# A change to a kernel

A Trainium2 kernel in raw Bass. Each change is traced through the code before it is run; then its result is given, and at the end why.

## The inputs

From the reference program:

~~~python
D_MODEL = 1024
BATCH = 1
SEQ = 1024
DEPTH = 1
DEC_BATCH = 8
DEC_SEQ = 4
PAST_LEN = 1024
PAGE_SIZE = 128
POOL_WIDTH = D_MODEL // 2
POOL_WINDOWS = (2, 4, 8, 16)
POOL_GROUP = POOL_WIDTH // len(POOL_WINDOWS)
POOL_HIST = max(POOL_WINDOWS) - 1
ATTN_WIDTH = D_MODEL - POOL_WIDTH
HEAD_DIM = 64
N_HEADS = ATTN_WIDTH // HEAD_DIM
IDX_HEADS = 4
IDX_DIM = 64
TOPK_MAX = 256
Q_BLOCK = 128
D_FF = 4 * D_MODEL
NORM_EPS = 1e-6
NEG_INF = -1e30
IN_SPLITS = (POOL_WIDTH, ATTN_WIDTH, ATTN_WIDTH, ATTN_WIDTH,
             IDX_HEADS * IDX_DIM, IDX_DIM, IDX_HEADS)
IN_WIDTH = sum(IN_SPLITS)
kernel_name = 'hymba_pool_dsa_hybrid_step'
_drawn_inputs = setup_inputs
def setup_inputs(seed: int = 0) -> dict:
    key = jax.random.key(seed)
    ks = jax.random.split(key, 20)
    n_pages = PAST_LEN // PAGE_SIZE
    n_used = DEC_BATCH * n_pages
    n_pool = (n_used * 5) // 4
    f32 = jnp.float32
    nrm = lambda k, s, sc=1.0: jax.random.normal(k, s, f32) * sc
    page_table = jax.random.permutation(ks[7], n_pool)[:n_used].reshape(DEC_BATCH, n_pages).astype(jnp.int32)
    return {
        'x_prompt': nrm(ks[0], (BATCH, SEQ, D_MODEL)),
        'x_sample': nrm(ks[1], (DEC_BATCH, DEC_SEQ, D_MODEL)),
        'cache_k': nrm(ks[2], (DEPTH, n_pool, PAGE_SIZE, N_HEADS, HEAD_DIM)),
        'cache_v': nrm(ks[3], (DEPTH, n_pool, PAGE_SIZE, N_HEADS, HEAD_DIM)),
        'cache_kidx': nrm(ks[4], (DEPTH, n_pool, PAGE_SIZE, IDX_DIM)),
        'state_pool': nrm(ks[5], (DEPTH, DEC_BATCH, POOL_HIST, POOL_WIDTH)),
        'page_table': page_table,
        'ln1': 1.0 + nrm(ks[8], (DEPTH, D_MODEL), 0.1),
        'w_in': nrm(ks[9], (DEPTH, D_MODEL, IN_WIDTH), D_MODEL ** -0.5),
        'w_pool': nrm(ks[10], (DEPTH, len(POOL_WINDOWS), POOL_GROUP, POOL_GROUP), POOL_GROUP ** -0.5),
        'pool_scale': 1.0 + nrm(ks[11], (DEPTH, POOL_WIDTH), 0.1),
        'w_out': nrm(ks[12], (DEPTH, D_MODEL, D_MODEL), D_MODEL ** -0.5),
        'ln2': 1.0 + nrm(ks[13], (DEPTH, D_MODEL), 0.1),
        'w_ff1': nrm(ks[14], (DEPTH, D_MODEL, D_FF), D_MODEL ** -0.5),
        'w_ff2': nrm(ks[15], (DEPTH, D_FF, D_MODEL), D_FF ** -0.5),
        'ln_f': 1.0 + nrm(ks[16], (D_MODEL,), 0.1),
    }
def setup_inputs(seed=0):
    import zlib
    import numpy as np
    out = dict(_drawn_inputs(seed))
    spreads = {}
    factors = {}
    for name, (base, spread) in spreads.items():
        noise = np.random.default_rng([zlib.crc32(name.encode()), seed]).standard_normal(out[name].shape)
        drawn = base * np.exp(spread * noise) if base else spread * noise
        out[name] = __import__('jax').numpy.asarray(drawn.astype(out[name].dtype))
    for name, factor in factors.items():
        out[name] = (out[name] * factor).astype(out[name].dtype)
    return out
~~~

## The kernel

This version passes the check below. Parts that the changes do not touch are left out, as marked.

~~~python
import concourse.bass as bass
from concourse import mybir
from contextlib import ExitStack
def hymba_pool_dsa_step(nc, x_prompt, x_sample, cache_k, cache_v, cache_kidx, state_pool, page_table,
                        ln1, w_in, w_pool, pool_scale, w_out, ln2, w_ff1, w_ff2, ln_f,
                        y_prompt, y_sample, k_prompt, v_prompt, kidx_prompt, pool_prompt,
                        k_sample, v_sample, kidx_sample, pool_sample):
    F = mybir.dt.float32
    R = mybir.dt.float32r
    I = mybir.dt.int32
    BF = mybir.dt.bfloat16
    U8 = mybir.dt.uint8
    ALU = mybir.AluOpType
    ACT = mybir.ActivationFunctionType
    P = 128
    NP, D = x_prompt.shape[1], x_prompt.shape[2]
    NB, TS = x_sample.shape[0], x_sample.shape[1]
    NS = NB * TS
    T = NP + NS
# ... lines 20 to 22 left out
    NPG = page_table.shape[1]
    NPOOL = cache_k.shape[1]
# ... lines 25 to 29 left out
    DFF = w_ff1.shape[2]
    EPS = 1e-6
    NEG = -1e30
    TOPK = min(256, NP // 4)
    NT = NP // P + 1
# ... lines 35 to 37 left out
    TT = [(0, 3), (3, 6), (6, 9)]
    rows = [P] * (NT - 1) + [NS]
    SK = NPG * PAGE + NS
    G = 2
# ... lines 42 to 58 left out
    FG = 4
    NG = DFF // (FG * P)
# ... lines 61 to 81 left out
    with ctx:
# ... lines 83 to 88 left out
        A_V = A_K + C4 * T * 4
# ... lines 90 to 115 left out
        XB = QB * P * 4
        xblk = [at(f"xblk{i}", A_K + i * T * 4 if i < C4 else A_V + (i - C4) * XB, [P, QB, P], F) for i in range(C4 + 1)]
        xslot = [m if m < C4 else m - C4 + 1 if m < KC - 1 else C4 for m in range(KC)]
        sqacc = at("sqacc", A_V + 2 * XB, [P, T], F)
# ... lines 120 to 200 left out
        pages = sm("pages", [1, NB * NPG], I)
        ssq = sm("ssq", [P, NT])
        nrm = sm("nrm", [P, 5, NT])
# ... lines 204 to 207 left out
        ones = at("ones", small[0], [P, P], F)
        rep_r = at("rep_r", small[0], [NS, G, P], R)
        rep = sm("rep", [NS, G, P])
# ... lines 211 to 237 left out
        bank = [ctx.enter_context(nc.psum_tensor(f"bank{b}", [P, 512], F)) for b in range(8)]
        plan, uses = {}, [0] * 8
        def take(name, b):
            plan[name] = (b, uses[b])
            uses[b] += 1
        for i in range(3):
            for k in range(KC):
                take(("xT", 1, i, k), 4 + k % 4)
        take("hist", 6)
        def plan_proj(n):
            for g in range(3):
                take(("proj", n, g), 3 * (n % 2) + g)
        def plan_rows(n):
            for i in range(3):
                take(("rows", n, i), 6 + i % 2)
        head_tiles = [(0, 0), (1, 0), (0, 1), (0, 2), (1, 1), (1, 2)]
        for q, (n, g) in enumerate(head_tiles):
            take(("proj", n, g), q % 4)
        plan_proj(2)
        plan_rows(N_KI)
        for b in range(NB):
            take(("kidxT", b), 3 + b % 2)
        for i in range(3):
            take(("ssc", i), i)
        scored = []
        for pair in range(0, len(ranked), 2):
            for h in range(IH):
                for j in ranked[pair:pair + 2]:
                    for hf, c in enumerate(range(0, P * (j + 1), 512)):
                        take(("score", j, h, hf), 5 + len(scored) % 3)
# ... lines 268 to 270 left out
        for i in range(3):
            take(("ssum", i), 3 + i % 2)
        take("utail", 7)
# ... lines 274 to 277 left out
        for c in range(C4):
            for g in range(3):
                take(("pool", c, g), 3 * (c % 2) + g)
# ... lines 281 to 286 left out
        for u, (j, c) in enumerate(units):
            for hf in range(n_half(j)):
                for e in range(2):
                    take(("qk", 2 * u + e, hf), 2 * (chunks % 2) + e)
                chunks += 1
        turns = 0
        for i, (j, h) in enumerate(heads):
            for hf in range(n_half(j)):
                take(("pT", i, hf), 4 + turns % 2)
                turns += 1
        for q in range(NU // 2):
            take(("o", q), 6 + q % 2)
        def on_act(i, hf):
            return hf == 0 or i % 2 == 0
        KM = C4
        k_tiles = [(m, g) if g < 3 else None for m in range(KM) for g in range(4)]
        v_tiles = [(m, g) for m in range(KM, KC) for g in range(3)]
        v_upto = [min(G * NPG, (8 * t + 12) // 5) for t in range(len(v_tiles))]
        for g in range(G):
            for p in range(NPG):
                for j in range(BG):
                    take(("kT", g, p, j), 3 + (BG * p + j) % 3)
            for i in range(3):
                take(("sqk", g, i), i)
        for t in range(3 * KM):
            take(("proj", N_OUT + t // 3, t % 3), 6 + t % 2)
        for g in range(G):
            for i in range(3):
                take(("spT", g, i), 3 + i)
            take(("so", g), 7 - g)
            take(("soT", g), 7 - g)
        for m in range(KM, KC):
            for g in range(3):
                take(("proj", N_OUT + m, g), 3 * (m % 2) + g)
        take(("hs", 0), 7)
        take(("hs", 1), 7)
        take(("smp", 0), 6)
        take(("smp", 1), 7)
        take("smpT", 6)
        take(("R", 0), 7)
        take(("R", 1), 7)
        take(("hs", 2), 6)
        take(("R", 2), 7)
# ... lines 330 to 334 left out
        LB = 2 + FPS * (NG - 1)
# ... lines 336 to 341 left out
        for g in range(2):
            take(("ssqy", g), 7)
            for t in range(*TT[g]):
                for i in range(2):
                    take(("yT", t, i), 4 + (2 * t + i) % 3)
        for name, b in (((6, 0), 4), ((7, 0), 5), ((8, 0), 6), ((6, 1), 0), ((7, 1), 1), ((8, 1), 2)):
            take(("yT",) + name, b)
        take(("ssqy", 2), 7)
# ... lines 350 to 429 left out
        def begin(pe, name):
            b, u = plan[name]
            if u:
                pe.wait_ge(free[b], u)
            return bank[b]
# ... lines 435 to 456 left out
        def _(sp):
            def x_rows(t):
                src = xp[t] if t < NT - 1 else xs_d
                sp.dma_start(xrow[0:rows[t], t, :], src).then_inc(s_x[t], 16)
# ... lines 461 to 467 left out
            sp.dma_start(g2[:, :], ln2[0].rearrange("(k p) -> p k", p=P), allow_slow_non_contiguous=True).then_inc(s_const, 16)
            sp.dma_start(pscale[:, :], pool_scale[0].rearrange("(k p) -> p k", p=P),
                         allow_slow_non_contiguous=True).then_inc(s_const, 16)
# ... lines 471 to 477 stand in the diff
                    w_load(sp, 2)
                for p in range(NPG):
                    pages_in(kidx_rows[:, b, p, :], cki, b, p, s_kl[b])
# ... lines 481 to 490 left out
            def unit_load(i):
                src, g, p = (ck, cv)[i // (G * NPG)], i // NPG % G, i % NPG
# ... lines 493 to 496 left out
                if PS <= i < PS + G * NPG:
                    wait_full(sp, ("kT", (i - PS) // NPG, (i - PS) % NPG, BG - 1))
                elif i >= PS:
                    sp.wait_ge(s_pv, i - PS + 1 - G * NPG)
# ... lines 501 to 516 left out
            for i in range(2 * G * NPG):
# ... lines 518 to 531 left out
            sp.wait_ge(s_pv, G * NPG)
            sp.dma_start(w_att[:, :, :], wout[:, C4:KC, :]).then_inc(s_watt, 16)
            sp.dma_start(lnfc[:, :], ln_f.rearrange("(k p) -> p k", p=P), allow_slow_non_contiguous=True).then_inc(s_lf, 16)
            def down_load(s, i, n0, back):
                n = n0 + i
                sp.wait_ge(s_wlo, n - 1 + 8 * back)
                dst = w_raw[n % 2][:, :].rearrange("p (k n) -> p k n", k=FG)
# ... lines 539 to 545 stand in the diff
                    down_load(r, i, N_FF + 2 * FG, r)
            for i in range(FG):
                down_load(NG - 1, i, N_FF + FG + 8 * (NG - 1), 0)
            for t in range(NT):
# ... lines 550 to 554 left out
        def _(pool):
# ... lines 556 to 586 left out
            for g in range(G):
# ... lines 588 to 591 left out
            pool.wait_ge(s_rep, G * H)
# ... lines 593 to 661 left out
            def pool_part(c, i):
# ... lines 663 to 682 left out
                else:
                    did(nc.gpsimd.tensor_tensor(cur[:, 16:32], cur[:, 16:32], rcnt[:, c, :], ALU.mult))
# ... lines 685 to 696 left out
            def spread(q):
                j, half = q // 2, q % 2
                pool.wait_ge(s_rd, q + 1)
                if q >= 2:
                    wait_full(pool, ("o", q - 2))
                nc.gpsimd.tensor_copy(rdenb[:, q % 2, :, :],
                                      rden[:, j % 2, 4 * half:4 * half + 4].unsqueeze(2).broadcast_to([P, 4, DH])).then_inc(s_rb, 1)
# ... lines 704 to 709 left out
            def mask_sum(j):
                v, r, n = rows_of(j)
                pool.wait_ge(s_mrk, j - ranked[0])
                nc.gpsimd.tensor_tensor(cum[0:r, 0:n], cum[0:r, 0:n], flag[0:r, 0:n], ALU.add).then_inc(s_msum, 1)
                pool.wait_ge(s_msum, j - ranked[0])
                dst = v if j < QB else smask_r[0:r, 0:n]
# ... lines 716 to 724 stand in the diff
            pool.wait_ge(s_nm, H * QB // 2)
            nc.gpsimd.memset(zq[:, :, :, :, :], 0.0).then_inc(s_zq, 1)
            pool.wait_ge(s_zq, 1)
# ... lines 728 to 737 left out
            nc.gpsimd.memset(ones[:, :], 1.0).then_inc(s_one, 1)
# ... lines 739 to 761 left out
            def step_split(n0, r, prev_down, base_):
# ... lines 763 to 765 left out
                    else:
                        last = up_last(i - 2, r, base_)
                    ff_split(block_no(n0 + i, r), last)
                for i in range(FG):
# ... lines 770 to 776 stand in the diff
            for i in range(FG):
                n = n0 + i
                pool.wait_ge(s_w[n % 2], 16 * (n // 2 + 1))
                nc.gpsimd.tensor_tensor(wl_hi[i][:, :], w_raw[n % 2][:, :], zero_w, ALU.add).then_inc(s_whi, 1)
# ... lines 781 to 786 left out
        def _(act):
            act.dma_start(pages[0:1, :], page_table.rearrange("b p -> (b p)").rearrange("(a n) -> a n", a=1)).then_inc(s_page, 16)
# ... lines 789 to 791 left out
            def squares(i):
                a, b_ = TT[i]
                for t in range(a, b_):
# ... lines 795 to 797 left out
                    nc.scalar.activation(sqjunk[t % 2][0:rows[t], :], xrow[0:rows[t], t, :], ACT.Square,
                                         accum_out=ssq[0:rows[t], t:t + 1]).then_inc(s_sq, 1)
                act.wait_ge(s_ms, i + 1)
                nc.scalar.activation(nrm[:, 1, a:b_], nrm[:, 0, a:b_], ACT.Sqrt).then_inc(s_rt, 1)
# ... lines 802 to 809 left out
            def root(name, g):
                c = slice(*TT[g])
                wait_evac(act, name)
                nc.scalar.activation(nrm[:, 1, c], nrm[:, 0, c], ACT.Sqrt).then_inc(s_rt, 1)
# ... lines 814 to 820 left out
            def rows_out(n, dst, i):
                a, b_ = TB[i]
                b = plan[("rows", n, i)][0]
                if i < 2:
                    evac(("rows", n, i), dst[:, a:b_, :], bank[b][:, :].rearrange("p (t n) -> p t n", n=P))
                else:
                    evac(("rows", n, i), dst[0:NS, NT - 1, :], bank[b][0:NS, 0:P])
# ... lines 828 to 858 left out
            for i, (a, b_) in enumerate(TB):
                name = ("rows", N_KI, i)
# ... lines 861 to 864 left out
            for i in range(3):
                wait_evac(act, ("rows", N_KI, i))
# ... lines 867 to 925 left out
            def k_rows_store(c):
                for i in range(3):
                    wait_evac(act, ("rows", N_K + c, i))
# ... lines 929 to 932 left out
            for c in range(C4):
# ... lines 934 to 937 left out
                else:
                    if c >= 2:
                        wait_full(act, ("rows", N_V + c - 2, 2))
                    proj_count(N_V + c, vchunk[:, c % 2, :], vrow[:, :, P * (c - 1):P * c])
            act.wait_ge(s_pooled, C4)
            for c in range(C4):
                if c == 0:
                    proj_count(N_K, kT[:, 0, :], vrow[:, :, P * (C4 - 1):P * C4])
                    for i in range(3):
                        wait_evac(act, ("rows", N_V + C4 - 1, i))
# ... lines 948 to 1015 left out
            def h_out(m, g):
                n, (t0, w) = N_OUT + m, TG[g]
                evac(("proj", n, g), acc[:, m, t0:t0 + w], bank[plan[("proj", n, g)][0]][:, 0:w])
# ... lines 1019 to 1023 left out
            page_out(0)
            h_out(*k_tiles[0])
            for i in range(G * NPG):
                if i + 1 < G * NPG:
# ... lines 1028 to 1035 stand in the diff
                    name = ("spT", g, i)
                    if i < 2:
                        evac(name, sprobT[:, g, 4 * i:4 * i + 4, :], bank[plan[name][0]][:, :].rearrange("p (t n) -> p t n", n=P))
                    else:
# ... lines 1040 to 1051 left out
            def h_square(x):
# ... lines 1053 to 1055 left out
                if m == 0:
                    dst = sqacc[:, t0:t0 + w]
# ... lines 1058 to 1063 left out
            def h_block(m, g):
                h_out(m, g)
# ... lines 1066 to 1075 left out
            for t, (m, g) in enumerate(v_tiles):
# ... lines 1077 to 1083 left out
                if m == KC - 1 and g == 1:
                    root(("hs", 0), 0)
                    soT_out(1)
            root(("hs", 1), 1)
# ... lines 1088 to 1092 left out
            root(("hs", 2), 2)
# ... lines 1094 to 1103 left out
                        t0, w = TG[g]
                        act.wait_ge(s_fs, q0 + q + 3 * FG * r)
                        nc.scalar.activation(hid_hi[slot][:, i, t0:t0 + w], relu[:, (q - 1) % 3, 0:w],
                                             ACT.Copy).then_inc(s_fh, 1)
# ... lines 1108 to 1114 stand in the diff
                ff_high(0, 6 * FG, 2 + FPS, 2 * r2)
            act.wait_ge(*down_done(2 + FPS * (NG - 2), 0))
            ff_high((NG - 1) % 2, 3 * FG * (NG - 1), 2 + FPS * (NG - 2), 0)
            act.wait_ge(s_lf, 16)
            def y_out(t):
# ... lines 1120 to 1123 left out
                nc.scalar.activation(dst, ps[0:rows[t], :], ACT.Identity, scale=nrm[0:rows[t], 4, t:t + 1]).then_inc(freeof(name), 1)
# ... lines 1125 to 1139 left out
            for t in range(*TT[2]):
# ... lines 1141 to 1147 left out
        def _(dve):
# ... lines 1149 to 1153 left out
            def newton(c):
                dve.wait_ge(s_rt, nms[0])
                step_rs(nc.vector.reciprocal(nrm[:, 2, c], nrm[:, 1, c]))
                step_rs(nc.vector.tensor_tensor(nrm[:, 3, c], nrm[:, 2, c], nrm[:, 2, c], ALU.mult))
                step_rs(nc.vector.tensor_tensor(nrm[:, 3, c], nrm[:, 3, c], nrm[:, 0, c], ALU.mult))
                step_rs(nc.vector.tensor_scalar(nrm[:, 3, c], nrm[:, 3, c], -0.5, 1.5, ALU.mult, ALU.add))
                step_rs(nc.vector.tensor_tensor(nrm[:, 4, c], nrm[:, 3, c], nrm[:, 2, c], ALU.mult))
            def stats(i):
                c = slice(*TT[i])
                dve.wait_ge(s_sq, TT[i][1])
                nc.vector.tensor_scalar(nrm[:, 0, c], ssq[:, c], 1.0 / D, EPS, ALU.mult, ALU.add).then_inc(s_ms, 1)
# ... lines 1165 to 1167 left out
            def scale(i):
                for t in range(*TT[i]):
                    v = xrow[0:rows[t], t, :]
                    nc.vector.tensor_scalar(v, v, nrm[0:rows[t], 4, t:t + 1], None, ALU.mult).then_inc(s_xsc, 1)
            def low(i):
                t0, w = TG[i]
                for k in range(KC):
                    name = ("xT", 1, i, k)
                    dve.wait_ge(s_hi, i * KC + k + 1)
                    nc.vector.scalar_tensor_tensor(xn_lo[:, k, t0:t0 + w], bank[plan[name][0]][:, 0:w], g1[:, k:k + 1],
                                                   xn_hi[:, k, t0:t0 + w].bitcast(F), ALU.mult,
                                                   ALU.subtract).then_inc(freeof(name), 1)
# ... lines 1180 to 1190 stand in the diff
            scale(0)
            stats(1)
            low(0)
            scale(1)
# ... lines 1195 to 1199 left out
            for c in range(C4):
                nc.vector.tensor_scalar(rcnt[:, c, :], count16[:, :], float(2 << c), 1.0 / (2 << c),
                                        ALU.min, ALU.mult).then_inc(s_rc, 1)
# ... lines 1203 to 1206 left out
            for c in range(C4):
                nc.vector.tensor_scalar(pscale[:, c:c + 1], pscale[:, c:c + 1], 1.0 / (2 << c), None, ALU.mult).then_inc(s_psc, 1)
# ... lines 1209 to 1217 left out
            for i in range(3):
                wait_evac(dve, ("rows", N_KI, i))
# ... lines 1220 to 1224 left out
            def sample_relu():
                dve.wait_ge(s_ws, IH * 16)
                for i in range(3):
# ... lines 1228 to 1233 left out
                    nc.vector.tensor_scalar(dst, src, 0.0, ws[:, 0:1], ALU.max, ALU.mult).then_inc(free[i], 1)
            relus = [0]
            def scores_sum(entries):
                for j, h, hf, c, w in entries:
                    name = ("score", j, h, hf)
                    dst = score[:, moff[j] + c:moff[j] + c + w]
                    if h == 0:
                        ps = wait_full(dve, name)
                        nc.vector.tensor_scalar(dst, ps[:, 0:w], 0.0, wq[:, j, 0:1], ALU.max, ALU.mult).then_inc(freeof(name), 1)
                    else:
# ... lines 1244 to 1246 left out
                        nc.vector.scalar_tensor_tensor(dst, bank[plan[name][0]][:, 0:w], wq[:, j, h:h + 1], dst,
                                                       ALU.mult, ALU.add).then_inc(freeof(name), 1)
# ... lines 1249 to 1270 left out
            step(nc.vector.tensor_tensor(lim[:, :], sgn[:, :], c_a[:, :], ALU.mult))
            after(0)
            step(nc.vector.tensor_tensor(lim[:, :], lim[:, :], c_b[:, :], ALU.add))
            step(nc.vector.tensor_scalar(sgn[:, :], sgn[:, :], 2.0, -1.0, ALU.mult, ALU.add))
            after(0)
            for i in range(NR - 1, -1, -1):
                v, r, n = rows_of(search[i])
                step(nc.vector.tensor_scalar(v, v, sgn[0:r, i:i + 1], None, ALU.mult))
                if i == ND:
                    after(0)
                    nc.vector.tensor_scalar(lack[:, :], sgn[:, :], 0.0, None, ALU.mult).then_inc(s_cand, 1)
# ... lines 1282 to 1284 left out
            def search_round(it):
# ... lines 1286 to 1300 left out
                nc.vector.tensor_scalar(delta[:, :], lack[:, :], 0.5 if it < ROUNDS - 1 else 0.0, bit, ALU.add,
                                        ALU.mult).then_inc(s_bs, 1)
# ... lines 1303 to 1311 left out
            step(nc.vector.scalar_tensor_tensor(thr[:, a_cols], th[:, a_cols], 1.5 * 2.0 ** -24, th[:, a_cols], ALU.mult, ALU.add))
            for i in range(ND, NR):
                v, r, n = rows_of(search[i])
                step(nc.vector.tensor_scalar(lim[:, i:i + 1], lim[:, i:i + 1], float(n - 1), 0.5, ALU.add, ALU.mult))
# ... lines 1316 to 1324 left out
            step(nc.vector.tensor_tensor(thr[:, a_cols], thr[:, a_cols], lack[:, a_cols], ALU.mult))
# ... lines 1326 to 1329 left out
            step(nc.vector.tensor_tensor(thr[:, :], thr[:, :], sgn[:, :], ALU.mult))
            for i, j in enumerate(search):
                v, r, n = rows_of(j)
                step(nc.vector.tensor_scalar(v, v, sgn[0:r, i:i + 1], None, ALU.mult))
            dve.wait_ge(s_pooled, C4)
            dve.wait_ge(s_pst, (NB + 2) * 16)
            def mask(j, part):
# ... lines 1337 to 1348 left out
                if part == 2 and j > ranked[0]:
                    nc.vector.scalar_tensor_tensor(cum[0:r, 0:n], cum[0:r, 0:n], need[0:r, i:i + 1], eq[0:r, 0:n],
                                                   ALU.is_le, ALU.mult).then_inc(s_mrk, 1)
# ... lines 1352 to 1356 left out
                if part == 4:
                    nc.vector.tensor_scalar(v, cum[0:r, 0:n], -NEG, NEG, ALU.mult, ALU.add).then_inc(s_mask, 1)
# ... lines 1359 to 1374 left out
            def logits(u):
# ... lines 1376 to 1378 left out
                for hf in range(n_half(j)):
                    w = min(512, P * (j + 1) - 512 * hf)
                    m = moff[j] + 512 * hf
                    for i in (2 * u, 2 * u + 1):
# ... lines 1383 to 1386 left out
                        if hf == n_half(j) - 1:
                            for k in range(n_half(j)):
                                wait_evac(dve, ("qk", i, k))
                            if n_half(j) == 2:
                                nc.vector.tensor_scalar(nmx[:, i % 4:i % 4 + 1], mx[:, i % 4, 0:1], mx[:, i % 4, 1:2],
                                                        -DH ** -0.5, ALU.max, ALU.mult).then_inc(s_nm, 1)
                            else:
                                nc.vector.tensor_scalar(nmx[:, i % 4:i % 4 + 1], mx[:, i % 4, 0:1], -DH ** -0.5, None,
                                                        ALU.mult).then_inc(s_nm, 1)
# ... lines 1396 to 1410 left out
            def o_norm(q):
# ... lines 1412 to 1415 left out
                nc.vector.tensor_tensor(onorm[:, q % 2, :, :], v[:, :, 0, :], onorm[:, q % 2, :, :], ALU.mult).then_inc(freeof(name), 1)
# ... lines 1417 to 1431 left out
            def s_logits(g):
# ... lines 1433 to 1440 left out
                nc.vector.tensor_scalar(nmx[:, g:g + 1], mx[:, 2 + g, 0:1], -DH ** -0.5, None, ALU.mult).then_inc(s_nm, 1)
# ... lines 1442 to 1448 left out
            for i in range(G * NPG):
# ... lines 1450 to 1453 left out
            for g in range(G):
# ... lines 1455 to 1461 left out
            def s_norm(g):
# ... lines 1463 to 1465 left out
                nc.vector.tensor_scalar(sorow[:, :], ps[:, :], rden[:, g, 0:1], None, ALU.mult).then_inc(freeof(("so", g)), 1)
            def h_add(x):
# ... lines 1468 to 1473 left out
                v = sqacc[:, t0:t0 + w]
# ... lines 1475 to 1479 left out
            def h_low(g):
                t0, w = TG[g]
                for k in range(KC):
                    dve.wait_ge(s_nh, KC * g + k + 1)
                    nc.vector.scalar_tensor_tensor(hn_lo[:, k, t0:t0 + w], acc[:, k, t0:t0 + w], g2[:, k:k + 1],
                                                   hn_hi[:, k, t0:t0 + w].bitcast(F), ALU.mult, ALU.subtract).then_inc(s_nl, 1)
            def root_columns(g):
                if g:
                    wait_full(dve, ("R", g - 1))
                nc.vector.tensor_copy(rootb[:, :, :], nrm[:, 4, slice(*TT[g])].unsqueeze(2).broadcast_to([P, 3, P])).then_inc(s_hb, 1)
            for t, (m, g) in enumerate(v_tiles):
# ... lines 1491 to 1493 left out
                if v_upto[t] == G * NPG and v_upto[t - 1] < G * NPG:
# ... lines 1495 to 1497 left out
                if m == KC - 1 and g == 1:
                    mean(("hs", 0), 0)
                    newton(slice(*TT[0]))
                    root_columns(0)
            mean(("hs", 1), 1)
            newton(slice(*TT[1]))
# ... lines 1504 to 1511 left out
            nc.vector.tensor_reduce(sqacc[:, NP:T], sqs[:, :, :].rearrange("p k t -> p t k"), mybir.AxisListType.X,
# ... lines 1513 to 1515 left out
            mean(("hs", 2), 2)
            newton(slice(*TT[2]))
# ... lines 1518 to 1520 left out
            def ff_low(slot, q0, base_, r, tiles=[(i, g) for i in range(FG) for g in range(3)]):
                for q in range(len(tiles) + 1):
                    if q < len(tiles):
# ... lines 1524 to 1528 left out
                        nc.vector.scalar_tensor_tensor(relu[:, q % 3, 0:w], bank[b][:, 0:w], 0.0, rstd_b[g][:, :],
                                                       ALU.max, ALU.mult).then_inc(free[b], 1)
# ... lines 1531 to 1536 left out
            def ff_sum(base_, r):
                for m in range(KC):
                    for g, (t0, w) in enumerate(TG):
                        b = 3 * (m % 2) + g
                        dve.wait_ge(full[b], ff_base[b] + base_ + m // 2 + 1 + FPS * r)
# ... lines 1542 to 1548 stand in the diff
                ff_sum(4 + FPS, 2 * r2)
            ff_low((NG - 1) % 2, 3 * FG * (NG - 1), 2 + FPS * (NG - 2), 0)
            ff_sum(4 + FPS * (NG - 2), 0)
            def y_add(q):
# ... lines 1553 to 1559 left out
            def y_out(t):
                name = ("yT", t, 1)
                ps = wait_full(dve, name)
                dst = yrow[:, t, 512:D] if t < NT - 1 else ysrow[:, 512:D]
                nc.vector.tensor_scalar(dst, ps[0:rows[t], :], nrm[0:rows[t], 4, t:t + 1], None, ALU.mult).then_inc(freeof(name), 1)
            for q, (g, i, m) in enumerate(last_tiles):
# ... lines 1566 to 1573 left out
                if g and e == 2:
                    mean(("ssqy", g - 1), g - 1)
                    newton(slice(*TT[g - 1]))
            y_add(len(last_tiles) - 1)
            mean(("ssqy", 2), 2)
            newton(slice(*TT[2]))
            for t in range(*TT[2]):
                y_out(t)
        @block.tensor
        def _(pe):
            pe.wait_ge(s_ident, 6 + IH)
            def mm(out, lhsT, rhs, start, stop):
                return nc.tensor.matmul(out, lhsT, rhs, start=start, stop=stop)
            def norm_T(i):
                a, b_ = TT[i]
                pe.wait_ge(s_xsc, b_)
                for k in range(KC):
                    ps = begin(pe, ("xT", 1, i, k))
                    for t in range(a, b_):
                        last = nc.tensor.transpose(ps[:, P * (t - a):P * (t - a) + rows[t]],
                                                   xrow[0:rows[t], t, P * k:P * k + P], ident[0:rows[t], 0:rows[t]])
                    last.then_inc(fullof(("xT", 1, i, k)), 1)
            def three(ps, a_hi, a_lo, b_hi, b_lo, first, end):
                mm(ps, a_hi, b_hi, first, False)
                mm(ps, a_hi, b_lo, False, False)
                return mm(ps, a_lo, b_hi, False, end)
            def proj_tile(n, g, by_k=False):
# ... lines 1601 to 1603 left out
                ps = begin(pe, ("proj", n, g))
# ... lines 1605 to 1616 left out
            def to_rows(n, src, i):
# ... lines 1618 to 1621 left out
                ps = begin(pe, ("rows", n, i))
                for t in range(a, b_):
                    last = nc.tensor.transpose(ps[0:rows[t], P * (t - a):P * (t - a) + P],
                                               src[:, P * t:P * t + rows[t]], ident[:, :])
                last.then_inc(fullof(("rows", n, i)), 1)
# ... lines 1627 to 1634 left out
            ps = begin(pe, "hist")
# ... lines 1636 to 1642 left out
            def kidx_T(b):
                ps = begin(pe, ("kidxT", b))
# ... lines 1645 to 1649 left out
            def sample_pages(b):
                if b == 0:
                    for i in range(2):
                        begin(pe, ("ssc", i))
                for h in range(IH):
                    for i in range(2):
                        r = slice(DI * i, DI * i + DI)
                        last = mm(bank[i][NS * h:NS * h + NS, :], zqi[r, i, h, NS * b:NS * b + NS], kidxT[r, b % 2, :],
# ... lines 1658 to 1660 left out
            def sample_own(b):
                if b == 0:
                    begin(pe, ("ssc", 2))
                for h in range(IH):
                    last = mm(bank[2][NS * h:NS * h + NS, 0:NS], zqi[0:DI, 0, h, NS * b:NS * b + NS], qiT[0:DI, 2, NP:T],
# ... lines 1666 to 1668 left out
            def prompt_scores(entries):
                for j, h, hf, c, w in entries:
                    name = ("score", j, h, hf)
                    ps = begin(pe, name)
                    t0 = P * j - RT
                    mm(ps[:, 0:w], qst[:, 0, h, t0:t0 + P], kst[:, c:c + w], True, False)
                    mm(ps[:, 0:w], qst[:, 1, h, t0:t0 + P], kst[:, c:c + w], False, True).then_inc(fullof(name), 1)
# ... lines 1676 to 1699 left out
            for i in range(3):
                w = 512 if i < 2 else NS
                ps = begin(pe, ("ssum", i))
                mm(ps[0:NS, 0:w], hsum[:, :], srel[:, 512 * i:512 * i + w], True, True).then_inc(fullof(("ssum", i)), 1)
# ... lines 1704 to 1718 left out
            for c in range(C4):
                pe.wait_ge(s_pooled, c + 1)
                for g, (t0, w) in enumerate(TG):
                    name = ("pool", c, g)
                    ps = begin(pe, name)
                    mm(ps[:, 0:w], wpool[:, c, :], pooled[:, c, t0:t0 + w], True, True).then_inc(fullof(name), 1)
# ... lines 1725 to 1734 left out
            def p_T(i):
                j, h = heads[i]
                pe.wait_ge(s_exp, i + 1)
                for hf in range(n_half(j)):
                    ps = begin(pe, ("pT", i, hf))
# ... lines 1740 to 1743 left out
            def pv(u):
                j, c = units[u]
                name = ("o", u // 2)
                ps = begin(pe, name) if c % 2 == 0 else bank[plan[name][0]]
# ... lines 1748 to 1751 left out
                for k in range(j + 1):
                    for e in range(2):
                        h = 2 * c + e
                        last = mm(ps[DH * e:DH * e + DH, c0:c0 + P], vrow[:, k, DH * h:DH * h + DH],
# ... lines 1756 to 1768 left out
            for i in range(3):
                wait_evac(pe, ("rows", N_V + C4 - 1, i))
# ... lines 1771 to 1786 left out
            pe.wait_ge(s_rep, G * H + 1)
            pe.wait_ge(s_mask, NR)
            def page_T(i):
                g, p = i // NPG, i % NPG
                pe.wait_ge(s_pg[i % PS], 16 * BG * (i // PS + 1))
                for j in range(BG):
                    ps = begin(pe, ("kT", g, p, j))
# ... lines 1794 to 1796 left out
            def sqk(i):
                g, p = i // NPG, i % NPG
                b = p // 4
                if p % 4 == 0:
                    begin(pe, ("sqk", g, b))
                c0 = PAGE * (p % 4)
                mm(bank[b][:, c0:c0 + PAGE], rep_r[:, g, :], smask_r[0:NS, PAGE * p:PAGE * p + PAGE], True, False)
                for c in range(C4):
                    for j in range(BG):
                        if c == 0:
                            wait_evac(pe, ("kT", g, p, j))
                        last = mm(bank[b][HQ * j:HQ * j + HQ, c0:c0 + PAGE],
# ... lines 1809 to 1812 left out
                if p == NPG - 1:
                    begin(pe, ("sqk", g, 2))
                    mm(bank[2][:, 0:NS], rep_r[:, g, :], smask_r[0:NS, NPG * PAGE:SK], True, False)
                    for c in range(C4):
                        for j in range(BG):
                            last = mm(bank[2][HQ * j:HQ * j + HQ, 0:NS],
# ... lines 1819 to 1821 left out
            def sp_T(g):
                pe.wait_ge(s_exp, len(heads) + g + 1)
                for i in range(3):
                    ps = begin(pe, ("spT", g, i))
# ... lines 1826 to 1830 left out
            def s_pv_(i):
# ... lines 1832 to 1836 left out
                ps = begin(pe, name) if p == 0 else bank[plan[name][0]]
                v = G * NPG + i
                pe.wait_ge(s_pg[v % PS], 16 * BG * (v // PS + 1))
                for j in range(BG):
                    last = mm(ps[HQ * j:HQ * j + HQ, :], sprobT[:, g, p, HQ * j:HQ * j + HQ], page[v % PS][:, j, :],
                              p == 0, False)
                last.then_inc(s_pv, 1)
                if p == NPG - 1:
                    for j in range(BG):
                        last = mm(ps[HQ * j:HQ * j + HQ, :], sprobT[0:NS, g, NPG, HQ * j:HQ * j + HQ],
                                  vrow[0:NS, NT - 1, :], False, True)
                    last.then_inc(fullof(name), 1)
            def so_T(g):
                wait_evac(pe, ("so", g))
                ps = begin(pe, ("soT", g))
# ... lines 1852 to 1854 left out
            def out_tile(m, g, part):
# ... lines 1856 to 1860 left out
                if part == 0:
                    begin(pe, ("proj", n, g))
                    pe.wait_ge(s_xb[xi], 32 if C4 <= m < KC - 1 else 16)
                    a, b_ = TT[g]
# ... lines 1865 to 1869 left out
                if part == 1 and g == 2:
                    mm(ps[:, NP - t0:w], wh[:, 0, :], cc_hi[:, 0, NP:T], False, False)
                for k in range(C4, KC) if part == 0 else range(C4):
                    h = NP - t0 if part == 1 and g == 2 and k == 0 else w
                    mm(ps[:, 0:h], wh[:, k, :], cc_hi[:, k, t0:t0 + h], False, False)
                    mm(ps[:, 0:w], wh[:, k, :], cc_lo[:, k, t0:t0 + w], False, False)
                    last = mm(ps[:, 0:w], wl[:, k, :], cc_hi[:, k, t0:t0 + w], False, k == C4 - 1)
# ... lines 1877 to 1887 stand in the diff
                pe.wait_ge(s_hb, g + 1)
                for t in range(*TT[g]):
                    c0 = P * (t - 3 * g)
                    last = nc.tensor.transpose(ps[:, c0:c0 + rows[t]], rootb[0:rows[t], t - 3 * g, :],
                                               ident[0:rows[t], 0:rows[t]])
# ... lines 1893 to 1899 stand in the diff
            page_T(0)
            k_tile(0)
            for i in range(G * NPG):
# ... lines 1903 to 1910 stand in the diff
                out_tile(m, g, 1)
                if t == 0:
                    sp_T(1)
                if t == 6:
# ... lines 1915 to 1924 left out
            def sample_out():
                wait_evac(pe, ("soT", G - 1))
                pe.wait_ge(s_watt, 16)
                for i in range(2):
                    ps = begin(pe, ("smp", i))
                    for c in range(C4):
                        last = mm(ps[NS * c:NS * c + NS, :], sampT[:, c, :], w_att[:, c, 512 * i:512 * i + 512], True, True)
                    last.then_inc(fullof(("smp", i)), 1)
            def sample_out_T():
# ... lines 1934 to 1936 left out
                ps = begin(pe, "smpT")
# ... lines 1938 to 1940 left out
                for k in range(KC):
                    last = mm(ps[:, NS * k:NS * k + NS], smp_sb[:, P * k:P * k + P], hsum[:, :], False, k == KC - 1)
# ... lines 1943 to 1973 left out
            for i, g in first_tiles:
                pe.wait_ge(s_wlo, N_FF + i + 1)
                if i == 0:
                    pe.wait_ge(s_nl, KC * (g + 1))
                up_tile(N_FF + i, i, g, 0, 0)
                if (i, g) == (0, 0):
                    sample_out()
# ... lines 1981 to 1993 stand in the diff
                down(1, N_FF + 2 * FG + 8, 4 + FPS, 2, 2 * r2)
            n0 = N_FF + FG + 8 * (NG - 2)
            up(n0, 2 + FPS * (NG - 2), 0)
            down((NG - 2) % 2, n0 + FG, 4 + FPS * (NG - 2), NG - 1, 0)
            def y_sums(g):
                ps = begin(pe, ("ssqy", g))
                pe.wait_ge(s_ypad, 1)
                pe.wait_ge(s_ysa, (KC - 1) * (g + 1))
                for t in range(*TT[g]):
                    last = mm(ps[:, t - 3 * g:t - 3 * g + 1], ysq[:, P * t:P * t + P], ones[:, 0:1], True, True)
                last.then_inc(fullof(("ssqy", g)), 1)
            def y_T(t, i):
                ps = begin(pe, ("yT", t, i))
                pe.wait_ge(s_yg, KC * (t // 3) + 4 * i + 4)
                for k in range(4):
                    last = nc.tensor.transpose(ps[0:rows[t], P * k:P * k + P], ygT[:, 4 * i + k, P * t:P * t + rows[t]],
                                               ident[:, :])
                last.then_inc(fullof(("yT", t, i)), 1)
            n0 = N_FF + FG + 8 * (NG - 1)
            slot = (NG - 1) % 2
            pe.wait_ge(s_fl, 3 * FG * NG)
# ... lines 2015 to 2029 left out
            for t in range(*TT[2]):
# ... lines 2031 to 2060 left out
~~~

## The check

Each version is built for the chip and then run in the instruction-level simulator with its race detector on. The run must end, and the outputs must be finite and agree with the reference within bounds. A version can fail by a data race, a semaphore race, a deadlock, NaN or inf, wrong values, a read of memory that it has not written, or a refusal by the build. The simulator fills memory that was never written with NaN and refuses most reads of bytes that still belong to an earlier tile.

## Change 1, to the kernel above

~~~diff
--- before.py
+++ after.py
@@ -471,7 +471,7 @@
             sp.dma_start(wpool[:, :, :], w_pool[0].rearrange("g c d -> c g d")).then_inc(s_const, 16)
             sp.wait_ge(s_page, 16)
             def pages_in(dst, src, b, p, sem_):
-                r = sp.value_load(pages[0:1, b * NPG + p:b * NPG + p + 1], min_val=0, max_val=NPOOL - 1)
+                r = sp.value_load(pages[0:1, b * NPG + p:b * NPG + p + 1])
                 sp.dma_start(dst, src[bass.ds(r, 1)].rearrange("o t d -> (o t) d")).then_inc(sem_, 16)
             for b in range(NB):
                 if b == 2:
@@ -539,7 +539,7 @@
                 sp.dma_start(dst, wf2[s, i]).then_inc(s_w[n % 2], 16)
             for i in range(2, FG):
                 up_load(0, i, N_FF, 0)
-            with sp.Fori(0, NG - 1) as r:
+            for r in range(NG - 1):
                 for i in range(FG):
                     up_load(r + 1, i, N_FF + FG, r)
                 for i in range(FG):
@@ -716,9 +716,9 @@
                 nc.gpsimd.tensor_scalar(dst, cum[0:r, 0:n], -NEG, NEG, ALU.mult, ALU.add).then_inc(s_mask, 1)
             def rows_half(q0, q1):
                 for q in range(q0, q1):
+                    spread(q)
                     if q % 2 == 1 and q // 2 + ranked[0] + 1 <= QB:
                         mask_sum(q // 2 + ranked[0] + 1)
-                    spread(q)
                     if q >= 1:
                         o_low(q - 1)
             rows_half(0, QB + 2)
@@ -770,7 +770,7 @@
                     last = up_last(i + 2, r, base_) if i < 2 else down_last(i - 2, r, base_ + 2)
                     ff_split(block_no(n0 + FG + i, r), last)
             step_split(N_FF + FG, 0, [up_last(2, 0, 0), up_last(3, 0, 0)], 2)
-            with pool.Fori(0, NG - 2) as r:
+            for r in range(NG - 2):
                 step_split(N_FF + FG + 8, r, [down_last(2, r, 4), down_last(3, r, 4)], 2 + FPS)
             n0 = N_FF + FG + 8 * (NG - 1)
             pool.wait_ge(full[5], ff_base[5] + LB - 2)
@@ -1028,8 +1028,8 @@
                     page_out(i + 1)
                 if i == NPG:
                     s_exp_(0)
-                if i and k_tiles[i]:
-                    h_out(*k_tiles[i])
+                if i + 1 < G * NPG and k_tiles[i + 1]:
+                    h_out(*k_tiles[i + 1])
             s_exp_(1)
             def spT_out(g):
                 for i in (0, 2):
@@ -1108,7 +1108,7 @@
             def down_done(base_, r):
                 return full[5], ff_base[5] + base_ + FPS * r
             ff_high(0, 0, 0, 0, first_tiles)
-            with act.Fori(0, (NG - 2) // 2) as r2:
+            for r2 in range((NG - 2) // 2):
                 act.wait_ge(full[5], ff_base[5] + 2 + 2 * FPS * r2)
                 ff_high(1, 3 * FG, 2, 2 * r2)
                 act.wait_ge(*down_done(2 + FPS, 2 * r2))
@@ -1180,11 +1180,12 @@
             def mean(name, g):
                 ps = wait_full(dve, name)
                 n = 2 if name == ("hs", 2) else 3
+                o = 4 if name == ("hs", 1) else 0
                 if n == 2:
                     nc.vector.tensor_scalar(nrm[0:NS, 0, NT - 1:NT], ps[0:NS, 2:3], 1.0 / D, EPS, ALU.mult,
                                             ALU.add).then_inc(s_hmean, 1)
                     dve.wait_ge(s_hmean, 1)
-                nc.vector.tensor_scalar(nrm[:, 0, TT[g][0]:TT[g][0] + n], ps[:, 0:n], 1.0 / D, EPS, ALU.mult,
+                nc.vector.tensor_scalar(nrm[:, 0, TT[g][0]:TT[g][0] + n], ps[:, o:o + n], 1.0 / D, EPS, ALU.mult,
                                         ALU.add).then_inc(freeof(name), 1)
                 nms[0] += 1
             stats(0)
@@ -1542,7 +1543,7 @@
                         v = acc[:, m, t0:t0 + w]
                         nc.vector.tensor_tensor(v, bank[b][:, 0:w], v, ALU.add).then_inc(free[b], 1)
             ff_low(0, 0, 0, 0, first_tiles)
-            with dve.Fori(0, (NG - 2) // 2) as r2:
+            for r2 in range((NG - 2) // 2):
                 ff_low(1, 3 * FG, 2, 2 * r2)
                 ff_sum(4, 2 * r2)
                 ff_low(0, 6 * FG, 2 + FPS, 2 * r2)
@@ -1877,11 +1878,12 @@
                 if part == 1:
                     last.then_inc(fullof(("proj", n, g)), 1)
             def h_sums(g):
-                ps = begin(pe, ("hs", g))
+                ps = bank[7] if g == 1 else begin(pe, ("hs", g))
+                o = 4 if g == 1 else 0
                 pe.wait_ge(s_one, 1)
                 pe.wait_ge(s_sqa, sq_adds.index((KC - 1, g)) + (1 if g < 2 else 2))
                 for t in range(*TT[g]):
-                    last = mm(ps[0:rows[t], t - 3 * g:t - 3 * g + 1], sqacc[:, P * t:P * t + rows[t]], ones[:, 0:1], True, True)
+                    last = mm(ps[0:rows[t], o + t - 3 * g:o + t - 3 * g + 1], sqacc[:, P * t:P * t + rows[t]], ones[:, 0:1], True, True)
                 last.then_inc(fullof(("hs", g)), 1)
             def root_T(g):
                 ps = begin(pe, ("R", g))
@@ -1893,7 +1895,7 @@
                 last.then_inc(fullof(("R", g)), 1)
             pe.wait_ge(s_zq, 1 + 2 * C4)
             def k_tile(i):
-                if k_tiles[i]:
+                if i < G * NPG and k_tiles[i]:
                     pe.wait_ge(s_olo, 2 * min(TT[k_tiles[i][1]][1], QB))
                     out_tile(*k_tiles[i], 0)
                     out_tile(*k_tiles[i], 1)
@@ -1903,8 +1905,7 @@
                 if i + 1 < G * NPG:
                     page_T(i + 1)
                 sqk(i)
-                if i:
-                    k_tile(i)
+                k_tile(i + 1)
             sp_T(0)
             for t, (m, g) in enumerate(v_tiles[:-2]):
                 out_tile(m, g, 0)
@@ -1981,13 +1982,12 @@
                 if (i, g) == (0, 1):
                     sample_out_T()
                     root_T(0)
-                if (i, g) == (1, 0):
+                if (i, g) == (1, 1):
                     root_T(1)
-                if (i, g) == (1, 1):
                     h_sums(2)
                 if (i, g) == (0, 2):
                     root_T(2)
-            with pe.Fori(0, (NG - 2) // 2) as r2:
+            for r2 in range((NG - 2) // 2):
                 up(N_FF + FG, 2, 2 * r2)
                 down(0, N_FF + 2 * FG, 4, 1, 2 * r2)
                 up(N_FF + FG + 8, 2 + FPS, 2 * r2)
~~~

### Trace

1. Hunks in order.
 - SP `value_load`: drops `min_val`, `max_val`; touches `pages` and the page DMAs.
 - SP, Pool, ACT, DVE, PE: `Fori` becomes Python `range`; touches `w_raw`, `s_wlo`, `s_w`, `full[5]`, the FF banks 0..5.
 - Pool `rows_half`: `spread(q)` moves before `mask_sum`.
 - ACT: `h_out` for `k_tiles[i + 1]` instead of `k_tiles[i]`.
 - DVE `mean`: columns 4..6 for `("hs", 1)`, bank 7.
 - PE `h_sums`: for g = 1 uses `bank[7]` with no `begin`, columns 4..6.
 - PE `k_tile`: guard, and call `k_tile(i + 1)` after `sqk(i)`.
 - PE: `root_T(1)` moves from (1, 0) to (1, 1), before `h_sums(2)`.

2. `value_load`. The register still holds a page id. `page_table` comes from a permutation of n_pool = 80, so values are 0..79 and the address stays inside the cache. Whether the builder wants a range for `bass.ds(r, 1)` is not printed, and the Trainium skill does not say. A small risk remains.

3. Unrolled loops. NG = 4096/(4*128) = 8. SP: r = 0..6; at r = 0 `up_load(1, ...)`, at r = 3 `up_load(4, ...)`, at r = 6 `up_load(7, ...)`; then `down_load(NG - 1, ...)`, as before. Pool: r = 0..5. ACT, DVE and PE: r2 = 0, 1, 2, giving 2*r2 = 0, 2, 4. The helpers already take plain integers outside the loops: `up_load(0, i, N_FF, 0)`, `down_load(NG - 1, ...)`, `step_split(..., 0, ...)`, `ff_sum(4 + FPS * (NG - 2), 0)`. A printed wait such as `s_wlo >= n - 1 + 8 * back` gets the same number for each trip. All five engines are converted, so the values agree. Some helper bodies are left out.

4. Is any kT or proj tile issued or drained twice or never? `k_tiles` has 16 entries, with None at indices 3, 7, 11, 15. PE now emits tile 0, then at i = 0 tile 1, at i = 1 tile 2, at i = 2 nothing, at i = 7 tile 8, at i = 14 None, at i = 15 `k_tile(16)`, closed by `i < G * NPG`. ACT emits `h_out` of 0, then at i = 0 of 1, at i = 7 of 8, and stops at `i + 1 < G * NPG`. Each tile appears once on both sides.

5. Does the new order block? PE: `page_T(0)`, tile 0, `page_T(1)`, `sqk(0)`, tile 1, `page_T(2)`, `sqk(1)`, tile 2. ACT: `page_out(0)`, tile 0, `page_out(1)`, tile 1, `page_out(2)`, tile 2. Banks alternate 6, 7, 6; tile 2's `begin` waits for the drain of tile 0, which ACT issues before `page_out(1)`. At ACT i = 8: `page_out(9)`, `s_exp_(0)`, tile 9; PE has finished `sqk(7)` before tile 8. No cycle there. Tile 4 is now asked for before `page_T(5)` rather than after it. The SP lines that place weight loads among the page waits are left out, so that prefetch distance cannot be confirmed.

6. Pool order. At q = 1 `spread(1)` waits `s_rd >= 2` and then `mask_sum(3)` runs (ranked starts at 2: TOPK = 256, two tiles of 128). At q = 3 it is `spread(3)`, then `mask_sum(4)`; at q = 11 `spread(11)`, then `mask_sum(8)`. `spread(q)` concerns row q // 2, and the mask made after it serves row q // 2 + 3, so the rows themselves do not form a cycle. A cycle would need DVE to wait for the previous mask sum before it emits the matching `s_rd`; those DVE lines are left out. Open.

7. `root_T(1)`. Bank 7 order in the plan is hs0, hs1, smp1, R0, R1, R2; PE still issues R0, R1, R2 in that order. `h_sums(2)` uses bank 6 through `begin`. Before it now stands the up tile (1, 1). If FF tiles use bank 3*(i%2)+g, as `ff_sum` shows for its m, tile (1, 1) has bank 4, not the bank of (0, 1), so no drain that needs R1 is waited for. R1 still precedes `h_sums(2)`. The order of `first_tiles` is left out.

8. `h_sums(1)`. Columns first: PE writes `o + t - 3`, t = 3..5, thus 4..6 on 128 partitions; DVE reads `ps[:, 4:7]`. Every byte is written. `start=True` clears bits, not data, so hs0's columns 0..2 keep their values. Counts: the plan still holds both names; `full[7]` goes up once each, `free[7]` once each, so `smp1` waits for both drains. Values are right.

9. What orders the hs1 matmuls against the drain of hs0? Formerly `begin(pe, ("hs", 1))` waited `free[7]` to include `mean(("hs", 0), 0)`. Now the remaining waits are `s_one >= 1` and `s_sqa >= sq_adds.index((KC - 1, 1)) + 1`. The latter comes from DVE's `h_add` of (7, 1). DVE at t = 10, tile (7, 1), runs its per-tile lines, then `mean(("hs", 0), 0)`, which reads `bank[7]` columns 0..2, then `newton`. If `h_add` of (7, 1) is among the lines before the mean, its increment arrives while the mean is still to come, and PE may write bank 7 during that read. If it came one trip later, `newton`'s wait on `s_rt` (ACT's root follows `wait_evac` of hs0) would order it.

10. Which placement? Lines 1491 to 1493 are left out. On ACT `h_block(m, g)` drains the current tile, and `root(("hs", 0), 0)` follows the lines of (7, 1); likewise `mean(("hs", 1), 1)` follows the trip of (7, 2). This fits each trip adding its own tile, with the mean lagging one tile. The printed helper also waits for the exact tile, and a move to fresh columns gains time only if the removed wait was not already implied. PE tile (7, 2) lies in bank 5 and its `begin` waits only for older drains there, so it gives no order on hs0.

11. Do separate columns help? The PSUM page of the Trainium skill states that a TensorE write and a VectorE read in one bank and quadrant collide even at disjoint columns. Both accesses span all four quadrants of bank 7. A semaphore chain could clear this, but the printed chain has lost its link.

12. Weighing. Loop unrolling and the tile shift hold by count. The open points are the Pool swap, the SP prefetch and the register without bounds. The strongest fault is the PE write of hs1 into bank 7 unordered with DVE's read of hs0; it would be reported before any value is compared. The forecast is a PSUM bank race, moderated by the unseen place of `h_add`.

Verdict before the run: it fails with a data race (chance of passing: 36 in 100).

### Result

The version failed with a data race.

~~~text
PsumBankConflict: PSUM bank conflict (core 0): DVE READ(bank7) and the earlier PE WRITE(bank7) both use PSUM bank 7, partitions 0-31, and nothing orders them: the earlier instruction is PE instruction #3770 and engine DVE is only synchronized with PE instructions through #3736.
Prior Instruction I-12219 :  PE Matmult out=[dt.float32@bank7_set+6:[[512, 128], [1, 1]]] in=[dt.float32@ones_152_set:[[128, 128], [1, 1]], dt.float32@sqacc_73_set+640:[[1056, 128], [1, 128]]] start_tensor_calc=True stop_tensor_calc=True tile_size=(128, 128) tile_position=(0, 0)  update:S[bank7_full]++1
Current Instruction I-6432 : DVE TensorScalarPtr wait:S[bank7_full]>=46 out=[dt.float32@nrm_147_set:[[45, 128], [1, 3]]] in=[dt.float32@bank7_set:[[512, 128], [1, 3]], 0.0009765625, 0.000001] op0=AluOpType.mult reverse0=False op1=AluOpType.add reverse1=False apply_transpose=False is_tensor_scalar_addr=False is_scalar_tensor_tensor=False is_tensor_tensor_scan=False negate_second_output=False  update:S[bank7_free]++1
Prior Instruction Traceback:
  File 
~~~

## Trying a fix

Step 9 found it: `sqacc`+640 into `bank7`+6 is column t = 5 of `h_sums(1)` (PE #3770); DVE's read, `bank7_full` >= 46, is `mean(("hs", 0), 0)`, ordered only through #3736. `begin` must return for g = 1; the shifted columns can stay.

~~~diff
--- before.py
+++ after.py
@@ -1879,5 +1879,5 @@
                     last.then_inc(fullof(("proj", n, g)), 1)
             def h_sums(g):
-                ps = bank[7] if g == 1 else begin(pe, ("hs", g))
+                ps = begin(pe, ("hs", g))
                 o = 4 if g == 1 else 0
                 pe.wait_ge(s_one, 1)
~~~

`begin` makes PE wait on `free[7]` until the drain of hs0 has counted, so its write to columns 4..6 follows DVE's read. Plan counts are untouched, and the passing kernel had this wait. Columns still agree in `h_sums` and `mean`. The stopped run may have hidden a fault in the moved `root_T(1)` or the unrolled loops; both keep their bank order and wait counts as far as printed, so a pass is likely. Chance of passing: 87 in 100.

The patched version passed the check.

The pass confirms that the restored wait orders the hs1 write after hs0's drain; it was not run on a chip. It cures the fault, but gives up overlapping hs1's matmuls with that drain, and leaves the shifted columns without use. "`begin` must return" is too strong: an explicit wait on `free[7]` in `h_sums` would serve. The other hunks passed together, so none is proven alone.

## Why change 1 failed

The PSUM page of the Trainium skill decides by bank and quadrant: separate columns keep values apart, not accesses. Before the change `begin` protected bank 7 by waiting on `free[7]`; the waits left, `s_one` and `s_sqa`, did not order PE after that drain.

A chip is exposed too (not run): overlapping accesses of this kind raise `PSUM_COLLISION`, and the reader mostly gets wrong data.

The trace in hindsight. The forecast was right. Steps 9 and 11 decided it and hold. Step 10 placed `h_add` of (7, 1) before the mean by inference from ACT's order and from the purpose of the edit, since the DVE lines are left out; the missing order that the run reported supports it. Steps 2, 3, 5, 6 and 7 also rested on lines or builder rules that are not printed; the patched version keeps those edits, which settles those doubts for the build and simulator only.

To carry over. When a change skips a bank's free wait because the new matmul writes unused columns, look for another wait that orders the write after the bank's pending reader; accesses of two engines that share a bank and a quadrant need that order, whatever their columns.
